# A change to a kernel

A Trainium2 kernel in raw Bass for eight cores. Each change is traced through the code before it is run; then its result is given, and at the end why.

## The inputs

From the reference program:

~~~python
D_MODEL = 1024
BATCH = 1
SEQ = 1024
DEPTH = 1
CTX_LEN = 256
GRID_W = 64
POOL_WIDTH = D_MODEL
POOL_GROUPS = 4
POOL_GROUP_DIM = POOL_WIDTH // POOL_GROUPS
POOL_WINDOWS = (2, 4, 8, 16)
N_HEADS = 16
QK_NOPE = 128
QK_ROPE = 64
V_DIM = 128
Q_LORA = 256
KV_LORA = 128
MLA_WIDTH = N_HEADS * V_DIM
ROPE_THETA = 10000.0
Q_BLOCK = 128
NORM_EPS = 1e-6
IN_SPLITS = (POOL_WIDTH, POOL_WIDTH, Q_LORA, KV_LORA + QK_ROPE, MLA_WIDTH, D_MODEL, D_MODEL)
IN_WIDTH = sum(IN_SPLITS)
kernel_name = "hybrid_pool_mla_prefix_dit_block"
_drawn_inputs = setup_inputs
def setup_inputs(seed: int = 0) -> dict:
    key = jax.random.key(seed)
    ks = jax.random.split(key, 20)
    f32 = jnp.float32
    n = lambda k, shape, s: jax.random.normal(k, shape, f32) * s
    return {
        "x": n(ks[0], (BATCH, SEQ, D_MODEL), 1.0),
        "c": n(ks[1], (BATCH, D_MODEL), 1.0),
        "ctx": n(ks[2], (BATCH, CTX_LEN, D_MODEL), 1.0),
        "c_ctx": n(ks[3], (D_MODEL,), 1.0),
        "ada_w": n(ks[4], (DEPTH, D_MODEL, 3 * D_MODEL), D_MODEL ** -0.5),
        "ada_b": n(ks[5], (DEPTH, 3 * D_MODEL), 0.02),
        "norm_g": 1.0 + n(ks[6], (DEPTH, D_MODEL), 0.05),
        "w_in": n(ks[7], (DEPTH, D_MODEL, IN_WIDTH), D_MODEL ** -0.5),
        "b_gate": n(ks[8], (DEPTH, 2 * D_MODEL), 0.02),
        "w_pool": n(ks[9], (DEPTH, POOL_GROUPS, POOL_GROUP_DIM, POOL_GROUP_DIM), POOL_GROUP_DIM ** -0.5),
        "pool_scale": 1.0 + n(ks[10], (DEPTH, POOL_WIDTH), 0.1),
        "q_norm_g": 1.0 + n(ks[11], (DEPTH, Q_LORA), 0.05),
        "w_qb": n(ks[12], (DEPTH, Q_LORA, N_HEADS * (QK_NOPE + QK_ROPE)), Q_LORA ** -0.5),
        "kv_norm_g": 1.0 + n(ks[13], (DEPTH, KV_LORA), 0.05),
        "w_kvb": n(ks[14], (DEPTH, KV_LORA, N_HEADS * (QK_NOPE + V_DIM)), KV_LORA ** -0.5),
        "w_proj_pool": n(ks[15], (DEPTH, POOL_WIDTH, D_MODEL), POOL_WIDTH ** -0.5),
        "w_proj_mla": n(ks[16], (DEPTH, MLA_WIDTH, D_MODEL), MLA_WIDTH ** -0.5),
        "w_out": n(ks[17], (DEPTH, D_MODEL, D_MODEL), D_MODEL ** -0.5),
        "final_g": 1.0 + n(ks[18], (D_MODEL,), 0.05),
    }
def setup_inputs(seed=0):
    import zlib
    import numpy as np
    out = dict(_drawn_inputs(seed))
    spreads = {}
    factors = {'ctx': 8.0,
     'ada_b': 4.093,
     'norm_g': 2.679,
     'b_gate': 8.0,
     'q_norm_g': 8.0,
     'kv_norm_g': 8.0}
    for name, (base, spread) in spreads.items():
        noise = np.random.default_rng([zlib.crc32(name.encode()), seed]).standard_normal(out[name].shape)
        drawn = base * np.exp(spread * noise) if base else spread * noise
        out[name] = __import__('jax').numpy.asarray(drawn.astype(out[name].dtype))
    for name, factor in factors.items():
        out[name] = (out[name] * factor).astype(out[name].dtype)
    return out
~~~

## The kernel

This version passes the check below. Parts that the changes do not touch are left out, as marked.

~~~python
from contextlib import ExitStack
import numpy as np
import concourse.bass as bass
from concourse import mybir
F32 = mybir.dt.float32
F32R = mybir.dt.float32r
BF16 = mybir.dt.bfloat16
ACT = mybir.ActivationFunctionType
ALU = mybir.AluOpType
AX_X = mybir.AxisListType.X
CORES = 8
P = 128
D = 1024
KT = D // P
SEQ = 1024
CTX = 256
XT = SEQ // P
CT = CTX // P
NKT = XT + CT
KEYS = NKT * P
BANK = 512
HEADS = 16
# ... lines 23 to 26 left out
ROPE = 64
RH = ROPE // 2
# ... lines 29 to 31 left out
KVL = 128
KVW = KVL + ROPE
WINDOWS = (2, 4, 8, 16)
GROUPS = len(WINDOWS)
GD = D // GROUPS
HALO = max(WINDOWS) // 2
LO_ROWS = 32
HALO_ROWS = 2 * LO_ROWS
QKT = KT // 4
# ... lines 41 to 50 left out
V_END = 43
PW = 2048
# ... lines 53 to 59 stand in the diff
STEP_UNITS = [[("gm", 0)], [("mix", 0), ("gp", 0)], [("gp", 1)], [("gm", 1)], [("pp", 0)], [("pp", 1)],
              [("mp", 0)], [("pm", 0), ("pm", 1)], [("gm", 2)], [("mp", 1)], [("gm", 3)], [("pm", 2)], [("pm", 3)],
# ... lines 62 to 64 left out
UNIT_PIECES = {"gm": 2, "gp": 2, "mp": 2, "mm": 2, "pp": 2, "pm": 1, "mix": 1, "wo": 4, "gate": 0}
RAW_KINDS = ("scale", "shift", "x", "qn", "qr", "kb", "mix", "gate")
# ... lines 67 to 73 stand in the diff
    pieces = list(FIRST_PIECES)
    for units in STEP_UNITS + [TAIL_UNITS]:
# ... lines 76 to 79 left out
    return pieces
PIECES = stream_order()
# ... lines 82 to 88 stand in the diff
def unit_pieces(unit):
    kind, n = unit
    return [(kind, n * UNIT_PIECES[kind] + j) for j in range(UNIT_PIECES[kind])]
def step_pieces(h):
    units = STEP_UNITS[h] if h < HEADS else TAIL_UNITS if h == HEADS else []
    pieces = [p for u in units for p in unit_pieces(u) if p in SPLIT_AT]
    if HALVED in units:
        del pieces[0]
# ... lines 97 to 103 stand in the diff
def lo_on_pool(p):
    return p in POOL_LOW
# ... lines 106 to 134 left out
W_USES = w_uses()
W_AT = {u: n for n, u in enumerate(W_USES)}
W_BANK = [(n + (n > W_AT["o", PAIRS - 1]) + (n > W_AT["pm", 6])) % 2 for n in range(len(W_USES))]
# ... lines 138 to 155 stand in the diff
ROW_AT = {r: n for n, r in enumerate(ROWS)}
TANH = [u for u in W_USES if u[0] in ("gm", "gp", "mp", "mm")]
# ... lines 158 to 165 left out
        self.engine, self.sem, self.n = engine, sem, 0
# ... lines 167 to 170 left out
def mm3(nc, out, ah, al, bh, bl, first, last):
    nc.tensor.matmul(out, ah, bh, start=first, stop=False)
    nc.tensor.matmul(out, ah, bl, start=False, stop=False)
    return nc.tensor.matmul(out, al, bh, start=False, stop=last)
def build_program(nc, k):
    with ExitStack() as ctx:
        def sb(name, shape, dt=F32, place=ctx):
            return place.enter_context(nc.sbuf_tensor(name, shape, dt))
        def sem(name):
            return ctx.enter_context(nc.semaphore(name))
        ident = sb("ident", [P, P])
        ones = sb("ones", [P, 1])
# ... lines 183 to 189 left out
        mod_shift = sb("mod_shift", [P, KT, 2])
        gain = sb("gain", [P, KT, 2])
        ssq = sb("ssq", [P, NKT + 1])
        rms = sb("rms", [P, NKT + 1])
        rstd = sb("rstd", [P, NKT + 1])
# ... lines 195 to 208 left out
        whi = sb("whi", [P, NH, PW], F32R)
# ... lines 210 to 220 stand in the diff
            xTH = sb("xTH", [P, XB, BANK], F32R, place)
# ... lines 222 to 230 left out
        ctokL = sb("ctokL", [P, NKT, KVL], F32R)
        with ExitStack() as place:
            wkv = sb("wkv", [P, KT, KVW], place=place)
            kv = sb("kv", [P, NKT, KVW], place=place)
            cn = sb("cn", [P, NKT, KVL], place=place)
            kr = sb("kr", [P, NKT, ROPE], place=place)
        qtH = sb("qtH", [P, HEADS, P], F32R)
        qtL = sb("qtL", [P, HEADS, P], F32R)
        q2T = sb("q2T", [P, HEADS, P], F32R)
        with ExitStack() as place:
            xr = sb("xr", [P, D], place=place)
            xh = sb("xh", [P, D], place=place)
        hTH = sb("hTH", [P, KT, P], F32R)
        hTL = sb("hTL", [P, KT, P], F32R)
        with ExitStack() as early:
            with ExitStack() as place:
                wx = sb("wx", [P, KT, 2, KVW], F32R, place)
# ... lines 248 to 250 left out
            with ExitStack() as place:
                q2 = sb("q2", [P, HEADS, 2, ROPE], F32R, place)
# ... lines 253 to 265 stand in the diff
            qnT = sb("qnT", [P, QLT, P], place=early)
            with ExitStack() as place:
# ... lines 268 to 299 left out
        psS = ctx.enter_context(nc.psum_tensor("psS", [P, 3 * BANK], F32))
        psT = [ctx.enter_context(nc.psum_tensor(f"psT{b}", [P, BANK], F32)) for b in range(2)]
        psO = ctx.enter_context(nc.psum_tensor("psO", [P, BANK], F32))
        psW = [ctx.enter_context(nc.psum_tensor(f"psW{b}", [P, BANK], F32)) for b in range(2)]
        const_in = sem("const_in")
        kv_in = sem("kv_in")
        halo_in = sem("halo_in")
        win_in = sem("win_in")
# ... lines 308 to 319 left out
        xh_zero = sem("xh_zero")
        ones_rdy = sem("ones_rdy")
        act_step = sem("act_step")
        dve_step = sem("dve_step")
# ... lines 324 to 329 left out
        rows_rdy = sem("rows_rdy")
        ada_ps = sem("ada_ps")
        scale_rdy = sem("scale_rdy")
        shift_rdy = sem("shift_rdy")
        wg_rdy = sem("wg_rdy")
        wgH_rdy = sem("wgH_rdy")
        wgL_rdy = sem("wgL_rdy")
        ssq_rdy = sem("ssq_rdy")
        rms_rdy = sem("rms_rdy")
# ... lines 339 to 358 stand in the diff
        lsq_rdy = sem("lsq_rdy")
# ... lines 360 to 395 left out
        def lo(p):
            return wlo[:, AT[p] % NR, :]
        def hi(p):
            return whi[:, SPLIT_AT[p] % NH, :]
# ... lines 400 to 427 left out
        def x_tile(t):
            return raw(("x", t // 2))[:, (t % 2) * D:(t % 2 + 1) * D]
# ... lines 430 to 436 left out
        def t_freed(n):
            return n + 1 - sum(1 for u in T_USES[:n + 1] if u[0] == "qn")
        def s_bank(b):
            return psS[:, b * BANK:(b + 1) * BANK]
        def end_bank(i):
# ... lines 442 to 455 stand in the diff
            for c in range(0, PW, step):
                cols = slice(c, c + step)
                last = engine.tensor_tensor(lo(p)[:, cols], raw(p)[:, cols], hi(p)[:, cols].bitcast(F32), ALU.subtract)
# ... lines 459 to 462 left out
        def _(sp):
            def piece(p):
                i = AT[p]
                if i >= NR:
# ... lines 467 to 473 stand in the diff
                        sp.wait_ge(gate_used, 2 * (j + 1))
                    else:
                        wait_used(sp, old)
                source = k.xk[p[1]] if p[0] == "x" else k.stream[STREAM_AT[p]]
                sp.dma_start(raw(p), source).then_inc(raw_in[i % NR], 16)
            def row_of(r):
                n = ROW_AT[r]
                if n == 0:
                    sp.wait_ge(hTL_rdy, 1)
                if n >= 2:
# ... lines 484 to 496 stand in the diff
                if p == ("gm", 2):
                    sp.wait_ge(l_ps, L_END)
                    sp.dma_start(wv[:], k.wv).then_inc(wv_in, 16)
# ... lines 500 to 504 left out
                if p == ("gate", 3):
                    wait_used(sp, ("pp", 3))
# ... lines 507 to 511 left out
            for c, half_rdy in enumerate((out0_rdy, out1_rdy)):
                sp.wait_ge(half_rdy, 1)
                cc = slice(c * BANK, (c + 1) * BANK)
                sp.dma_start(k.out[:, cc], resg[:, cc]).then_inc(out_done, 16)
            sp.wait_ge(out_done, 32)
        @block.gpsimd
        def _(pool):
            def low(p):
                if p in SPLIT_AT and lo_on_pool(p):
                    low_part(nc.gpsimd, p, POOL_PARTS).then_inc(lo_pool, 1)
# ... lines 522 to 527 stand in the diff
                q = slice(j * QKT, (j + 1) * QKT)
                nc.gpsimd.tensor_tensor(wg[:, q, :], wkv[:, q, :], gain[:, q, 1:2].to_broadcast([P, QKT, KVW]),
                                        ALU.mult).then_inc(wg_rdy, 1)
                pool.wait_ge(wg_rdy, 5 + j)
                nc.gpsimd.tensor_copy(wc[:, q, 0, :], wg[:, q, :]).then_inc(wgH_rdy, 1)
# ... lines 533 to 542 stand in the diff
            for t in range(0, NKT, 2):
                last = nc.gpsimd.tensor_tensor(ctokL[:, t:t + 2, :], cn[:, t:t + 2, :],
                                               ctokH[:, t:t + 2, :].bitcast(F32), ALU.subtract)
            last.then_inc(ctokL_rdy, 1)
            half = HEADS // 2
            pool.wait_ge(q2H_rdy, 1)
            nc.gpsimd.tensor_tensor(q2[:, 0:half, 1, :], qr[:, 0:half, :], q2[:, 0:half, 0, :].bitcast(F32),
                                    ALU.subtract).then_inc(q2L_rdy, 1)
# ... lines 551 to 555 left out
        def _(act):
            settle = Settled(act, act_step)
            def copy(out, x, scale=1.0):
                return nc.scalar.activation(out, x, ACT.Copy, scale=scale)
            def high(p):
# ... lines 561 to 564 left out
                copy(hi(p), raw(p)).then_inc(hi_rdy, 1)
            def ada_rows(m):
                act.wait_ge(rows_ps, m + 1)
                j = m % 4
                if m == 4:
                    act.wait_ge(ada_ps, 4)
                copy(ada_row[:, j * GD:(j + 1) * GD], s_bank(j % 2 if m < 4 else 2)[:, 0:GD]).then_inc(rows_rdy, 1)
            def turned_x(n):
                act.wait_ge(t_ps, n + 1)
# ... lines 574 to 590 stand in the diff
                copy(cTH[:, t0 * P:t1 * P], s_bank(u % 3)[:, 0:(t1 - t0) * P]).then_inc(l_act, 1)
            act.wait_ge(vt_in, 16)
            nc.scalar.activation(th_c[:].rearrange("p a j -> p j a"),
                                 vt[:, V_C:V_C + 2 * KT].rearrange("p (j a) -> p j a", j=2), ACT.Tanh, scale=0.5
# ... lines 595 to 608 stand in the diff
                    wait_raw(act, ("x", t // 2))
                    src = x_tile(t)
                else:
# ... lines 612 to 618 stand in the diff
                                     ).then_inc(ssq_rdy, 1)
            def root(t0, n, done):
                act.wait_ge(ssq_rdy, done)
# ... lines 622 to 632 stand in the diff
                turned_x(2 * t)
# ... lines 634 to 645 stand in the diff
            high(("u", 0))
            act.wait_ge(kvb_ps, 1)
            copy(kvrow[0:2, :], psO[0:2, 0:KVW]).then_inc(kvrow_rdy, 1)
            act.wait_ge(w_ps, W_AT["qa", 0] + 1)
# ... lines 650 to 656 stand in the diff
                copy(qnope[:, 4 * n:4 * n + 4, :], psT[T_AT["qn", n] % 2][:].rearrange("p (a n) -> p a n", n=P)
# ... lines 658 to 663 left out
            nc.scalar.activation(lrms[:], lss[:], ACT.Sqrt, scale=1.0 / KVL, bias=eps[:, 0:1]).then_inc(lrms_rdy, 1)
# ... lines 665 to 673 left out
            for u in range(L_KR, L_Q):
# ... lines 675 to 677 left out
                copy(k2L[:, t0 * P:(t0 + 2) * P], b[:, 2 * P:4 * P]).then_inc(l_act, 1)
            for n in range(HEADS // 4):
                if n == 1:
                    act.wait_ge(qr_rdy, 2)
                    copy(q2[:, :, 0, :], qr[:]).then_inc(q2H_rdy, 1)
                u = L_Q + n
                act.wait_ge(l_ps, u + 1)
# ... lines 685 to 691 stand in the diff
                    act.wait_ge(t_ps, T_PT + 3 * h)
                nc.scalar.activation(E[:], psS[:, 0:KEYS], ACT.Exp, bias=nmax[:, h:h + 1], accum_out=sums[:, h:h + 1]
# ... lines 694 to 729 left out
            for h in range(HEADS):
# ... lines 731 to 741 left out
                first = 0 if h == LATE_STEP else 2 if h == 1 else 1
# ... lines 743 to 780 left out
        def _(dve):
            settle = Settled(dve, dve_step)
            tt, stt, ts = nc.vector.tensor_tensor, nc.vector.scalar_tensor_tensor, nc.vector.tensor_scalar
            def sub_hi(out, x, h):
                return tt(out, x, h.bitcast(F32), ALU.subtract)
            def low(p):
                if p in SPLIT_AT and not lo_on_pool(p):
                    low_part(nc.vector, p).then_inc(lo_dve, 1)
# ... lines 789 to 802 left out
            def turned_x(n):
                dve.wait_ge(t_hi, n + 1)
                sub_hi(xTL[:, n % XB, :], psT[n % 2][:], xTH[:, n % XB, :]).then_inc(t_free, 1)
            def modulation(m):
                dve.wait_ge(ada_ps, m + 1)
                q = slice(m % 4 * QKT, (m % 4 + 1) * QKT)
                bias = (V_SC if m < 4 else V_SH) + m % 4 * QKT
                out = (mod_scale if m < 4 else mod_shift)[:, q, :]
                parts = turned_rows(m).rearrange("p (a j) -> p a j", j=2)
                step = stt(out=out, in0=parts, scalar=0.5,
                           in1=vt[:, bias:bias + QKT].unsqueeze(2).to_broadcast([P, QKT, 2]), op0=ALU.mult,
                           op1=ALU.add)
                if m >= 4:
                    step.then_inc(shift_rdy, 1)
                    return
                settle(step)
                ng = V_NG + m * QKT
                stt(out=gain[:, q, :], in0=out, scalar=1.0,
                    in1=vt[:, ng:ng + QKT].unsqueeze(2).to_broadcast([P, QKT, 2]), op0=ALU.add, op1=ALU.mult
                    ).then_inc(scale_rdy, 1)
                dve.wait_ge(scale_rdy, m + 1)
            def gained_weights(m):
                if m == 0:
                    dve.wait_ge(kv_in, 16)
                q = slice(m * QKT, (m + 1) * QKT)
                tt(wg[:, q, :], wkv[:, q, :], gain[:, q, 0:1].to_broadcast([P, QKT, KVW]), ALU.mult
                   ).then_inc(wg_rdy, 1)
            def gained_low(m):
# ... lines 831 to 882 stand in the diff
                turned_x(2 * t + 1)
                if t - 1 in SHIFT_AT:
# ... lines 885 to 907 stand in the diff
            dve.wait_ge(kvb_ps, 2)
            settle(nc.vector.tensor_copy(kvb[:].rearrange("p a n -> p (a n)"), s_bank(2)[:, 0:2 * KVW]))
            latents_of(NKT - 1)
            dve.wait_ge(w_ps, W_AT["qnT", 0] + 1)
# ... lines 912 to 918 stand in the diff
            def branch_in(g):
                dve.wait_ge(w_ps, W_AT["u", g] + 1)
                ts(pooled[:, g * GD:(g + 1) * GD], bank(("u", g))[:, 0:GD], cinv[:, g:g + 1], None, ALU.mult
                   ).then_inc(w_free, 1)
            dve.wait_ge(lsq_rdy, 1)
            nc.vector.tensor_reduce(lss[:], lsq[:], AX_X, ALU.add).then_inc(lss_rdy, 1)
# ... lines 925 to 930 left out
            first, second = kv[:, 0:XT, KVL:KVL + RH], kv[:, 0:XT, KVL + RH:KVW]
# ... lines 932 to 969 left out
            def query_rotary(n):
                dve.wait_ge(t_ps, T_AT["q2", n] + 1)
                nc.vector.tensor_copy(q2T[:, 4 * n:4 * n + 4, :],
                                      psT[T_AT["q2", n] % 2][:].rearrange("p (a n) -> p a n", n=P)).then_inc(t_free, 1)
            query_low(0)
            half = HEADS // 2
            dve.wait_ge(q2H_rdy, 1)
            sub_hi(q2[:, half:, 1, :], qr[:, half:, :], q2[:, half:, 0, :]).then_inc(q2L_rdy, 1)
# ... lines 978 to 980 left out
            query_rotary(1)
# ... lines 982 to 988 stand in the diff
                nc.vector.tensor_reduce(nmax[:, h:h + 1], psS[:, 0:KEYS], AX_X, ALU.max, negate=True
# ... lines 990 to 1135 left out
            ts(resg[:, 0:BANK], resg[:, 0:BANK], frms[:, 2:3], None, ALU.mult).then_inc(out0_rdy, 1)
        @block.tensor
        def _(pe):
            mm = nc.tensor.matmul
            def turn(out, x):
                return nc.tensor.transpose(out, x, ident[:])
            def w_bank(use):
                n = used_before(use)
                if n is not None:
# ... lines 1145 to 1152 stand in the diff
                        pe.wait_ge(t_free, t_freed(old))
                return psT[n % 2]
            def l_bank(u):
# ... lines 1156 to 1158 left out
                return s_bank(u % 3)
            def turn_rows(m):
# ... lines 1161 to 1168 stand in the diff
                              stop=True)
                last.then_inc(ada_ps, 1)
            def ada(m):
                p = ("scale" if m < 4 else "shift", m % 4)
                wait_raw(pe, p)
                if m == 0:
                    pe.wait_ge(cond32_rdy, 1)
                if m in (2, 3) or m > 4:
                    pe.wait_ge(rows_rdy, m - 1 if m < 4 else m)
                ps = s_bank(m % 2 if m < 4 else 2)
                for kt in range(KT):
                    q = slice(kt % QUADS * QUAD, (kt % QUADS + 1) * QUAD)
# ... lines 1181 to 1265 stand in the diff
            for kt in range(KT):
                last = mm(psO[0:2, 0:KVW], mod_shift[:, kt, :], wkv[:, kt, :], start=(kt == 0), stop=(kt == KT - 1))
# ... lines 1268 to 1270 left out
            pe.wait_ge(hTL_rdy, 1)
# ... lines 1272 to 1276 left out
            last.then_inc(w_ps, 1)
# ... lines 1278 to 1284 left out
            pe.wait_ge(w_free, W_AT["qa", 0] + 1)
# ... lines 1286 to 1297 stand in the diff
                    ps = l_bank(u)
# ... lines 1299 to 1302 left out
            pe.wait_ge(w_free, W_AT["qnT", 0] + 1)
# ... lines 1304 to 1346 left out
            for n in range(HEADS // 4):
                ps = t_bank(T_AT["q2", n])
                for i in range(4):
# ... lines 1350 to 1358 stand in the diff
                else:
                    pe.wait_ge(l_act, L_END)
                    pe.wait_ge(l_dve, l_dve_count(L_END - 1))
                    pe.wait_ge(t_free, t_freed(T_AT["q2", HEADS // 4 - 1]))
# ... lines 1363 to 1514 left out
def rope_tables():
    half = ROPE // 2
# ... lines 1517 to 1522 left out
def windows(core):
    own = np.arange(core * P, (core + 1) * P)
    halo = np.concatenate([own[0] - HALO + np.arange(HALO), own[-1] + 1 + np.arange(HALO)])
    win = np.zeros((P, 2, GROUPS, P), np.float32)
# ... lines 1527 to 1539 left out
def kernel(x, c, ctx, c_ctx, ada_w, ada_b, norm_g, w_in, b_gate, w_pool, pool_scale, q_norm_g, w_qb,
# ... lines 1541 to 1558 left out
            return feature_tiles(ada_w, 0, KT, {"shift": 0, "scale": D}[kind] + j * GD, GD)
# ... lines 1560 to 1594 left out
    for core in range(CORES):
        order = [(core + i) % XT for i in range(XT)]
        tiles = [x[t * P:(t + 1) * P] for t in order] + [ctx[t * P:(t + 1) * P] for t in range(CT)]
        xh = np.zeros((HALO_ROWS, D), np.float32)
# ... lines 1599 to 1605 left out
        win, cinv = windows(core)
# ... lines 1607 to 1618 left out
~~~

## The check

Each version is built for the chip and then run in the instruction-level simulator with its race detector on. The run must end, and the outputs must be finite and agree with the reference within bounds. A version can fail by a data race, a semaphore race, a deadlock, NaN or inf, wrong values, a read of memory that it has not written, or a refusal by the build. The simulator fills memory that was never written with NaN and refuses most reads of bytes that still belong to an earlier tile. The race detector takes semaphore waits and drains, with what follows from them, as order. Queue order serves between TensorE's matmuls and transposes, except in the row-tile case below; on another engine it does not order a compute instruction's write after an earlier compute instruction's read, whatever the distance. It also counts as data races, when nothing orders them, two engines on one PSUM bank and 32-partition quadrant, reads included; two matmuls from different row tiles of one tiling mode into one bank and quadrant; and two Pool instructions in which different Q7 cores both read or both write the same 16 partitions, the cores being counted from each operand's start partition. A wait on an engine's compute instruction covers its earlier compute instructions. Most reads of SBUF or PSUM bytes last written under another tensor's name are refused, padding included.

## Change 1, to the kernel above

~~~diff
--- before.py
+++ after.py
@@ -53,7 +53,8 @@
 NR = 5
 NH = 4
 WARM_UP = 14
-WARM_BETWEEN = (8, 8, 8, 12)
+WARM_TOKENS = (24, 20)
+WARM_SCALE = 8
 XB = 4
 QUADS, QUAD = 4, P // 4
 POOL_PARTS = 4
@@ -67,7 +68,7 @@
 GATE_AFTER = {("gm", 3): 0, ("pm", 2): 1, ("pm", 3): 2, ("mm", 0): 3}
 GATE_STEPS = (11, 12, 13, 14)
 LATE_STEP = 12
-FIRST_PIECES = [("scale", 0), ("scale", 1), ("scale", 2), ("scale", 3), ("x", 0), ("x", 1), ("shift", 0), ("x", 2),
+FIRST_PIECES = [("x", 0), ("scale", 0), ("scale", 1), ("scale", 2), ("scale", 3), ("x", 1), ("shift", 0), ("x", 2),
                 ("shift", 1), ("x", 3), ("shift", 2), ("x", 4), ("shift", 3), ("qa", 0), ("u", 0), ("qn", 0),
                 ("qn", 1), ("qr", 0), ("u", 1), ("kb", 0), ("u", 2), ("u", 3)]
 def stream_order():
@@ -82,7 +83,7 @@
 AT = {p: i for i, p in enumerate(PIECES)}
 SPLIT = [p for p in PIECES if p[0] not in RAW_KINDS]
 SPLIT_AT = {p: j for j, p in enumerate(SPLIT)}
-HIGH_AFTER = {9: [("qa", 0)]}
+HIGH_AFTER = {NKT - 1: [("qa", 0)]}
 HALVES = [p for p in PIECES if p[0] in ("gm", "gp", "mp", "mm", "pp", "wo") and p[1] % UNIT_PIECES[p[0]] < (
     2 if p[0] == "wo" else 1)]
 HALF_AT = {p: n for n, p in enumerate(HALVES)}
@@ -97,7 +98,7 @@
     if h + 1 < HEADS and HALVED in STEP_UNITS[h + 1]:
         pieces.append(unit_pieces(HALVED)[0])
     return pieces
-POOL_LOW = {("qa", 0), ("u", 0), ("u", 1), ("u", 2)}
+POOL_LOW = {("u", 0), ("u", 1), ("u", 2)}
 for _h in range(HEADS):
     POOL_LOW.update(step_pieces(_h)[0::2])
 POOL_LOW.update([("mm", 3), ("pm", 6), ("wo", 0), ("wo", 1)])
@@ -138,18 +139,17 @@
 def used_before(use):
     n = W_AT[use]
     return max((i for i in range(n) if W_BANK[i] == W_BANK[n]), default=None)
-T_USES = [("x", n) for n in range(2 * NKT)] + [("win", n) for n in range(4)]
+T_USES = [("x", n) for n in range(2 * NKT)]
 T_USES += [("qn", n) for n in range(HEADS // 4)] + [("q2", n) for n in range(HEADS // 4)]
 T_AT = {u: n for n, u in enumerate(T_USES)}
 T_PT = len(T_USES)
-T_ELSEWHERE = [T_AT["win", n] for n in (2, 3)]
 PT_CHUNKS = ((0, 4), (4, 8), (8, NKT))
 LATENT_CHUNKS = PT_CHUNKS
 L_KR = len(LATENT_CHUNKS)
 L_Q = L_KR + NKT // 2
 L_END = L_Q + HEADS // 4
-SHIFT_AT = (3, 5, 7, 9)
-HALO_AT = 7
+SHIFT_AT = (4, 6, 8, 9)
+SQUARES = [0, NKT] + list(range(1, NKT))
 END_PARTS = ((0, BANK), (BANK, BANK + BANK // 2), (BANK + BANK // 2, D))
 S_CHUNKS = ((0, 512), (512, 1024), (1024, KEYS))
 ROWS = [("mix", 0), ("mix", 1), ("mp", 0), ("mp", 1), ("mm", 0), ("mm", 1)]
@@ -210,11 +210,11 @@
         with ExitStack() as place:
             qnope = sb("qnope", [P, HEADS, P], place=place)
         wv = sb("wv", [P, HEADS, VD])
+        with ExitStack() as place:
+            hT = sb("hT", [P, KT, P], place=place)
         pooled = sb("pooled", [P, D])
         with ExitStack() as place:
             ada_row = sb("ada_row", [P, D], place=place)
-        with ExitStack() as place:
-            hT = sb("hT", [P, KT, P], place=place)
         row = sb("row", [P, 2, BANK])
         with ExitStack() as place:
             wc = sb("wc", [P, KT, 2, KVW], F32R, place)
@@ -253,13 +253,19 @@
             sb("wx_place", [P, 2 * KT * KVW], place=early)
             with ExitStack() as place:
                 wg = sb("wg", [P, KT, KVW], place=place)
-            gtH = sb("gtH", [P, 2, KT, P], F32R, early)
-            gtL = sb("gtL", [P, 2, KT, P], F32R, early)
+            with ExitStack() as place:
+                ws = sb("ws", [P, GROUPS, KT, P], place=place)
+            gtH1 = sb("gtH1", [P, 2, KT, P], F32R, early)
+            gtL1 = sb("gtL1", [P, 2, KT, P], F32R, early)
             th_c = sb("th_c", [P, KT, 2], place=early)
-            xrH = sb("xrH", [P, D], F32R, early)
-            xrL = sb("xrL", [P, D], F32R, early)
-            xhH = sb("xhH", [P, D], F32R, early)
-            win = sb("win", [P, 2, GROUPS * P], F32R, early)
+            with ExitStack() as place:
+                xrH = sb("xrH", [P, D], F32R, place)
+                xrL = sb("xrL", [P, D], F32R, place)
+                xhH = sb("xhH", [P, D], F32R, place)
+                win = sb("win", [P, 2, GROUPS * P], F32R, place)
+            gtH0 = sb("gtH0", [P, 2, KT, P], F32R, early)
+            gtL0 = sb("gtL0", [P, 2, KT, P], F32R, early)
+            gtH, gtL = (gtH0, gtH1), (gtL0, gtL1)
             with ExitStack() as place:
                 kvb = sb("kvb", [P, 2, KVW], place=place)
             qr = sb("qr", [P, HEADS, ROPE], place=early)
@@ -339,20 +345,25 @@
         xr_rdy = sem("xr_rdy")
         xrH_rdy = sem("xrH_rdy")
         xrL_rdy = sem("xrL_rdy")
+        xh_rdy = sem("xh_rdy")
+        xhH_rdy = sem("xhH_rdy")
         xhL_rdy = sem("xhL_rdy")
         t_ps = sem("t_ps")
         t_hi = sem("t_hi")
         t_free = sem("t_free")
         qn_free = sem("qn_free")
         win_ps = sem("win_ps")
-        win_free = sem("win_free")
+        win_act = sem("win_act")
+        win_dve = sem("win_dve")
+        own_ps = sem("own_ps")
+        own_free = sem("own_free")
         w_ps = sem("w_ps")
         w_free = sem("w_free")
-        hT_ps = sem("hT_ps")
         hT_rdy = sem("hT_rdy")
         hTH_rdy = sem("hTH_rdy")
         hTL_rdy = sem("hTL_rdy")
         gtH_rdy = sem("gtH_rdy")
+        gtL_rdy = sem("gtL_rdy")
         kvb_ps = sem("kvb_ps")
         kvrow_rdy = sem("kvrow_rdy")
         kv_rdy = sem("kv_rdy")
@@ -442,14 +453,9 @@
             c0, c1 = END_PARTS[i]
             return s_bank(i)[:, 0:c1 - c0]
         def turned_rows(m):
-            place = (psO[:], psW[0][:], psW[1][:], s_bank(2))[m] if m < 4 else psO[:]
-            return place[:, 0:2 * QKT]
-        def window_bank(n):
-            if n in (2, 3):
-                return s_bank(n % 2)
-            return (psW if n in (4, 5) else psT)[n % 2][:]
-        def window_sums(n, kt):
-            return window_bank(n)[:, kt % 2 * 2 * P:(kt % 2 + 1) * 2 * P].rearrange("p (g n) -> p g n", g=2)
+            return psO[:, m * 2 * QKT:(m + 1) * 2 * QKT]
+        def window_sums(kt):
+            return psW[kt % 2][:].rearrange("p (g n) -> p g n", g=GROUPS)
         def low_part(engine, p, parts=1):
             engine.wait_ge(hi_rdy, SPLIT_AT[p] + 1)
             step = PW // parts
@@ -467,7 +473,7 @@
                     kind, j = old = PIECES[i - NR]
                     if kind == "x":
                         sp.wait_ge(t_ps, 4 * (j + 1))
-                        sp.wait_ge(ssq_rdy, 2 * (j + 1) + (2 * j > HALO_AT))
+                        sp.wait_ge(ssq_rdy, 2 * j + 3)
                         if j == 0:
                             sp.wait_ge(xr_rdy, 1)
                     elif kind == "gate":
@@ -484,13 +490,12 @@
                     sp.wait_ge(w_free, W_AT[ROWS[n - 2]] + 1)
                 sp.dma_start(row[:, n % 2, :], k.rows[n:n + 1, :].to_broadcast([P, BANK])).then_inc(row_in[n % 2], 16)
             sp.dma_start(vt[:], k.vt).then_inc(vt_in, 16)
+            sp.dma_start(ident[:], k.ident).then_inc(const_in, 16)
             for p in PIECES:
-                if p == ("scale", 1):
-                    sp.dma_start(ident[:], k.ident).then_inc(const_in, 16)
-                if p == ("x", 0):
+                if p == ("scale", 0):
+                    sp.dma_start(xh[0:HALO_ROWS, :], k.xh).then_inc(halo_in, 16)
+                if p == ("scale", 2):
                     sp.dma_start(wkv[:], k.wkv).then_inc(kv_in, 16)
-                if p == ("x", 4):
-                    sp.dma_start(xh[0:HALO_ROWS, :], k.xh).then_inc(halo_in, 16)
                 if p == ("qr", 0):
                     sp.dma_start(kcs[:], k.kcs).then_inc(tab_in, 16)
                     sp.dma_start(cinv[:], k.cinv).then_inc(tab_in, 16)
@@ -522,6 +527,8 @@
             nc.gpsimd.memset(ones[:], 1.0).then_inc(ones_rdy, 1)
             pool.wait_ge(ones_rdy, 1)
             nc.gpsimd.memset(xhH[HALO_ROWS:P, :].bitcast(F32), 0.0).then_inc(xh_zero, 1)
+            pool.wait_ge(const_in, 16)
+            pool.dma_start(win[:], k.win).then_inc(win_in, 16)
             pool.wait_ge(xh_zero, 1)
             pool.wait_ge(wgL_rdy, 4)
             for j in range(4):
@@ -533,10 +540,6 @@
                 pool.wait_ge(wgH_rdy, 5 + j)
                 nc.gpsimd.tensor_tensor(wc[:, q, 1, :], wg[:, q, :], wc[:, q, 0, :].bitcast(F32), ALU.subtract
                                         ).then_inc(wgL_rdy, 1)
-            pool.wait_ge(xrH_rdy, 1)
-            pool.dma_start(win[:], k.win).then_inc(win_in, 16)
-            nc.gpsimd.tensor_tensor(xrL[:], xr[:], xrH[:].bitcast(F32), ALU.subtract).then_inc(xrL_rdy, 1)
-            low(("qa", 0))
             low(("u", 0))
             low(("u", 1))
             pool.wait_ge(ctokH_rdy, 1)
@@ -574,17 +577,17 @@
                 if n >= XB:
                     act.wait_ge(w_ps, (n - XB) // 2 + 1)
                 copy(xTH[:, n % XB, :], psT[n % 2][:]).then_inc(t_hi, 1)
-            def windowed(pair):
-                for n in range(4 * pair, 4 * pair + 4):
-                    if pair:
-                        act.wait_ge(win_ps, n - 3)
-                    else:
-                        act.wait_ge(t_ps, T_AT["win", n] + 1)
-                    if pair and n == 4:
-                        act.wait_ge(w_ps, W_AT["u", 1] + 1)
-                    for kt in (n % 4 * 2, n % 4 * 2 + 1):
-                        nc.scalar.activation(gtH[:, :, kt, :], window_sums(n, kt), ACT.Identity, scale=gain[:, kt, 0:1]
-                                             ).then_inc(gtH_rdy, 1)
+            def window_out(kt):
+                act.wait_ge(win_ps, kt + 1)
+                copy(ws[:, :, kt, :], window_sums(kt)).then_inc(win_act, 1)
+            def gained_window(pair, kt):
+                if pair == 0:
+                    act.wait_ge(win_act, KT // 2)
+                    act.wait_ge(win_dve, KT // 2)
+                else:
+                    act.wait_ge(gtL_rdy, KT)
+                nc.scalar.activation(gtH[pair][:, :, kt, :], ws[:, 2 * pair:2 * pair + 2, kt, :], ACT.Identity,
+                                     scale=gain[:, kt, 0:1]).then_inc(gtH_rdy, 1)
             def latents_out(u):
                 act.wait_ge(l_ps, u + 1)
                 t0, t1 = LATENT_CHUNKS[u]
@@ -595,14 +598,6 @@
                                  ).then_inc(th_c_rdy, 1)
             act.wait_ge(eps_rdy, 1)
             nc.scalar.activation(frms[:, 2:3], eps[:], ACT.Sqrt)
-            for j in range(4):
-                ada_rows(j)
-            for j in range(4):
-                act.wait_ge(wg_rdy, j + 1)
-                q = slice(j * QKT, (j + 1) * QKT)
-                copy(wx[:, q, 0, :], wg[:, q, :]).then_inc(wgH_rdy, 1)
-            turned_x(0)
-            turned_x(1)
             def square(t):
                 rows = P
                 if t < NKT:
@@ -612,7 +607,7 @@
                     act.wait_ge(halo_in, 16)
                     rows = HALO_ROWS
                     src = xh[0:rows, :]
-                n = t + (t > HALO_AT) if t < NKT else HALO_AT + 1
+                n = SQUARES.index(t)
                 if n:
                     act.wait_ge(ssq_rdy, n)
                 nc.scalar.activation(junk[0:rows, :], src, ACT.Square, accum_out=ssq[0:rows, t:t + 1]
@@ -622,11 +617,37 @@
                 rows = P if t0 < NKT else HALO_ROWS
                 nc.scalar.activation(rms[0:rows, t0:t0 + n], ssq[0:rows, t0:t0 + n], ACT.Sqrt, scale=1.0 / D,
                                      bias=eps[0:rows, 0:1]).then_inc(rms_rdy, 1)
+            def weights_high(j):
+                act.wait_ge(wg_rdy, j + 1)
+                q = slice(j * QKT, (j + 1) * QKT)
+                copy(wx[:, q, 0, :], wg[:, q, :]).then_inc(wgH_rdy, 1)
+            square(0)
+            root(0, 1, 1)
+            turned_x(0)
+            square(NKT)
+            root(NKT, 1, 2)
+            act.wait_ge(xr_rdy, 1)
+            copy(xrH[:], xr[:]).then_inc(xrH_rdy, 1)
+            rows = slice(0, HALO_ROWS)
+            act.wait_ge(xh_rdy, 1)
+            copy(xhH[rows, :], xh[rows, :]).then_inc(xhH_rdy, 1)
+            turned_x(1)
+            window_out(0)
             turned_x(2)
+            window_out(2)
+            square(1)
+            root(1, 1, 3)
+            ada_rows(0)
             turned_x(3)
-            square(0)
-            square(1)
-            root(0, 2, 2)
+            window_out(4)
+            ada_rows(1)
+            window_out(6)
+            weights_high(0)
+            weights_high(1)
+            ada_rows(2)
+            weights_high(2)
+            ada_rows(3)
+            weights_high(3)
             for t in range(2, NKT):
                 if t in SHIFT_AT:
                     ada_rows(4 + SHIFT_AT.index(t))
@@ -634,12 +655,12 @@
                 turned_x(2 * t + 1)
                 square(t)
                 if t % 2:
-                    root(t - 1, 2, t + 1 + (t > HALO_AT))
-                if t == HALO_AT:
-                    square(NKT)
-                    root(NKT, 1, t + 2)
+                    root(t - 1, 2, t + 2)
+                if t > 2:
+                    gained_window(0, t - 3)
                 for p in HIGH_AFTER.get(t, ()):
                     high(p)
+            gained_window(0, KT - 1)
             act.wait_ge(xrL_rdy, 1)
             act.wait_ge(hT_rdy, 1)
             copy(hTH[:], hT[:]).then_inc(hTH_rdy, 1)
@@ -650,7 +671,6 @@
             settle(nc.scalar.activation(junk[:, 0:QL], bank(("qa", 0))[:, 0:QL], ACT.Square, accum_out=qss[:, 0:1]))
             nc.scalar.activation(qss[:, 1:2], qss[:, 0:1], ACT.Sqrt, scale=1.0 / QL, bias=eps[:, 0:1]
                                  ).then_inc(qrms_rdy, 1)
-            windowed(0)
             high(("u", 1))
             def query(n):
                 act.wait_ge(t_ps, T_AT["qn", n] + 1)
@@ -685,7 +705,8 @@
                 nc.scalar.activation(qtH[:, 4 * n:4 * n + 4, :], s_bank(u % 3).rearrange("p (a n) -> p a n", a=4),
                                      ACT.Identity, scale=vt[:, V_KG:V_KG + 1]).then_inc(l_act, 1)
             high(("u", 3))
-            windowed(1)
+            for kt in range(KT):
+                gained_window(1, kt)
             def exponent(h):
                 act.wait_ge(nmax_rdy, h + 1)
                 if h:
@@ -831,52 +852,72 @@
                 q = slice(m * QKT, (m + 1) * QKT)
                 dve.wait_ge(wgH_rdy, m + 1)
                 sub_hi(wx[:, q, 1, :], wg[:, q, :], wx[:, q, 0, :]).then_inc(wgL_rdy, 1)
-            for j in range(4):
-                modulation(j)
-            for j in range(4):
-                gained_weights(j)
-                if j:
-                    gained_low(j - 1)
-            gained_low(3)
-            turned_x(0)
-            turned_x(1)
             def latents_of(t):
                 dve.wait_ge(w_ps, W_AT["kv", t] + 1)
                 ps = bank(("kv", t))
                 settle(ts(kv[:, t, :], ps[:, 0:KVW], rstd[:, t:t + 1], None, ALU.mult))
                 stt(out=kv[:, t, :], in0=ps[:, KVW:2 * KVW], scalar=rstd[:, t:t + 1], in1=kv[:, t, :], op0=ALU.mult,
                     op1=ALU.add).then_inc(w_free, 1)
-            def windowed(pair):
-                for n in range(4 * pair, 4 * pair + 4):
-                    dve.wait_ge(gtH_rdy, 2 * n + 2)
-                    for kt in (n % 4 * 2, n % 4 * 2 + 1):
-                        last = stt(out=gtL[:, :, kt, :], in0=window_sums(n, kt), scalar=gain[:, kt, 0:1],
-                                   in1=gtH[:, :, kt, :].bitcast(F32), op0=ALU.mult, op1=ALU.subtract)
-                    last.then_inc(win_free if pair else t_free, 1)
+            def window_out(kt):
+                dve.wait_ge(win_ps, kt + 1)
+                nc.vector.tensor_copy(ws[:, :, kt, :], window_sums(kt)).then_inc(win_dve, 1)
+            def gained_window(pair, kt):
+                dve.wait_ge(gtH_rdy, pair * KT + kt + 1)
+                stt(out=gtL[pair][:, :, kt, :], in0=ws[:, 2 * pair:2 * pair + 2, kt, :], scalar=gain[:, kt, 0:1],
+                    in1=gtH[pair][:, :, kt, :].bitcast(F32), op0=ALU.mult, op1=ALU.subtract).then_inc(gtL_rdy, 1)
+            def own_out(n):
+                dve.wait_ge(own_ps, n + 1)
+                nc.vector.tensor_copy(hT[:, 4 * n:4 * n + 4, :], psT[n][:].rearrange("p (a n) -> p a n", n=P)
+                                      ).then_inc(own_free, 1)
             def own_tokens(j):
                 dve.wait_ge(shift_rdy, j + 1)
-                if j == 0:
-                    dve.wait_ge(hT_ps, 1)
                 for kt in range(j * QKT, (j + 1) * QKT):
-                    last = ts(hT[:, kt, :], psS[:, kt * P:(kt + 1) * P], gain[:, kt, 0:1], mod_shift[:, kt, 0:1],
-                              ALU.mult, ALU.add)
+                    last = ts(hT[:, kt, :], hT[:, kt, :], gain[:, kt, 0:1], mod_shift[:, kt, 0:1], ALU.mult, ALU.add)
                 if j == 3:
                     last.then_inc(hT_rdy, 1)
             def inverse_rms(t0, n):
                 rows = P if t0 < NKT else HALO_ROWS
                 settle(nc.vector.reciprocal(rstd[0:rows, t0:t0 + n], rms[0:rows, t0:t0 + n]))
+            def weights(m):
+                modulation(m)
+                gained_weights(m)
+                gained_low(m)
+            dve.wait_ge(rms_rdy, 1)
+            inverse_rms(0, 1)
+            ts(xr[:], x_tile(0), rstd[:, 0:1], None, ALU.mult).then_inc(xr_rdy, 1)
+            turned_x(0)
+            rows = slice(0, HALO_ROWS)
+            dve.wait_ge(rms_rdy, 2)
+            inverse_rms(NKT, 1)
+            ts(xh[rows, :], xh[rows, :], rstd[rows, NKT:NKT + 1], None, ALU.mult).then_inc(xh_rdy, 1)
+            dve.wait_ge(xr_rdy, 1)
+            dve.wait_ge(xrH_rdy, 1)
+            sub_hi(xrL[:], xr[:], xrH[:]).then_inc(xrL_rdy, 1)
+            r = slice(LO_ROWS, HALO_ROWS)
+            dve.wait_ge(xhH_rdy, 1)
+            sub_hi(xhH[r, :], xh[r, :], xhH[r, :]).then_inc(xhL_rdy, 1)
+            turned_x(1)
+            window_out(1)
             turned_x(2)
+            window_out(3)
             turned_x(3)
-            dve.wait_ge(rms_rdy, 1)
-            inverse_rms(0, 2)
+            window_out(5)
+            weights(0)
+            window_out(7)
+            own_out(0)
+            own_out(1)
+            weights(1)
+            dve.wait_ge(rms_rdy, 3)
+            inverse_rms(1, 1)
+            weights(2)
+            weights(3)
             latents_of(0)
-            ts(xr[:], x_tile(0), rstd[:, 0:1], None, ALU.mult).then_inc(xr_rdy, 1)
-            dve.wait_ge(xr_rdy, 1)
-            nc.vector.tensor_copy(xrH[:], xr[:]).then_inc(xrH_rdy, 1)
+            latents_of(1)
+            dve.wait_ge(own_free, 2)
             for t in range(2, NKT):
-                if t > 2:
+                if t > 3:
                     if t % 2 == 0:
-                        dve.wait_ge(rms_rdy, t // 2)
+                        dve.wait_ge(rms_rdy, t // 2 + 2)
                         inverse_rms(t - 2, 2)
                     latents_of(t - 2)
                 turned_x(2 * t)
@@ -885,23 +926,18 @@
                     j = SHIFT_AT.index(t - 1)
                     modulation(4 + j)
                     own_tokens(j)
-                if t == HALO_AT + 1:
-                    rows = slice(0, HALO_ROWS)
-                    dve.wait_ge(rms_rdy, NKT // 2)
-                    inverse_rms(NKT, 1)
-                    settle(ts(xh[rows, :], xh[rows, :], rstd[rows, NKT:NKT + 1], None, ALU.mult))
-                    settle(nc.vector.tensor_copy(xhH[rows, :], xh[rows, :]))
-                    r = slice(LO_ROWS, HALO_ROWS)
-                    sub_hi(xhH[r, :], xh[r, :], xhH[r, :]).then_inc(xhL_rdy, 1)
-                for p in HIGH_AFTER.get(t, ()):
-                    low(p)
+                if t > 3:
+                    gained_window(0, t - 4)
             modulation(7)
             own_tokens(3)
-            dve.wait_ge(rms_rdy, NKT // 2 + 1)
+            low(("qa", 0))
+            dve.wait_ge(hTH_rdy, 1)
+            sub_hi(hTL[:], hT[:], hTH[:]).then_inc(hTL_rdy, 1)
+            dve.wait_ge(rms_rdy, NKT // 2 + 2)
             inverse_rms(NKT - 2, 2)
             latents_of(NKT - 2)
-            dve.wait_ge(hTH_rdy, 1)
-            sub_hi(hTL[:], hT[:], hTH[:]).then_inc(hTL_rdy, 1)
+            gained_window(0, KT - 2)
+            gained_window(0, KT - 1)
             dve.wait_ge(qrms_rdy, 1)
             settle(nc.vector.reciprocal(qss[:, 2:3], qss[:, 1:2]))
             ts(qn[:], bank(("qa", 0))[:, 0:QL], qss[:, 2:3], None, ALU.mult).then_inc(w_free, 1)
@@ -912,7 +948,6 @@
             for i in range(QLT):
                 last = ts(qnT[:, i, :], bank(("qnT", 0))[:, i * P:(i + 1) * P], qgs[:, i:i + 1], None, ALU.mult)
             last.then_inc(w_free, 1)
-            windowed(0)
             dve.wait_ge(w_free, W_AT["kv", NKT - 1] + 1)
             tt(kv[:, 0:XT, :], kv[:, 0:XT, :], kvb[:, 0:1, :].to_broadcast([P, XT, KVW]), ALU.add)
             tt(kv[:, XT:, :], kv[:, XT:, :], kvb[:, 1:2, :].to_broadcast([P, CT, KVW]), ALU.add).then_inc(kv_rdy, 1)
@@ -982,7 +1017,8 @@
             query_low(3)
             query_rotary(2)
             query_rotary(3)
-            windowed(1)
+            for kt in range(KT):
+                gained_window(1, kt)
             low(("u", 3))
             def maximum(h):
                 dve.wait_ge(s_ps, h + 1)
@@ -1145,8 +1181,10 @@
                     pe.wait_ge(w_free, n + 1)
                 return bank(use)
             def t_bank(n):
-                if n >= 2:
-                    old = n - 4 if n - 2 in T_ELSEWHERE else n - 2
+                if n in (4, 5):
+                    pe.wait_ge(own_free, n - 3)
+                elif n >= 2:
+                    old = n - 2
                     if old < T_PT and T_USES[old][0] == "qn":
                         pe.wait_ge(qn_free, T_USES[old][1] + 1)
                     else:
@@ -1161,8 +1199,6 @@
                 pe.wait_ge(rows_rdy, m + 1)
                 if m == 0:
                     pe.wait_ge(pick_rdy, 1)
-                if m > 4:
-                    pe.wait_ge(shift_rdy, m - 4)
                 for i in range(QKT):
                     o = m % 4 * QKT + i
                     last = mm(turned_rows(m)[:, 2 * i:2 * (i + 1)], ada_row[:, o * P:(o + 1) * P], pick[:], start=True,
@@ -1181,85 +1217,103 @@
                     last = mm(ps[q, 0:GD], cond32[:, kt, :], raw(p)[:, kt * GD:(kt + 1) * GD], start=(kt < QUADS),
                               stop=(kt >= KT - QUADS))
                 last.then_inc(rows_ps, 1)
-                if 0 < m < 4:
-                    turn_rows(m - 1)
             def warm(n):
                 for _ in range(n):
-                    mm(psT[1][:, 0:P], ones[:].to_broadcast([P, P]), ones[:].to_broadcast([P, P]), start=True,
+                    mm(psO[:, P:2 * P], ones[:].to_broadcast([P, P]), ones[:].to_broadcast([P, P]), start=True,
                        stop=True)
             pe.wait_ge(ones_rdy, 1)
             warm(WARM_UP)
-            for m in range(4):
-                ada(m)
-                warm(WARM_BETWEEN[m])
-            def latents_of(t):
-                if t:
+            def latents_of(t, tiles=range(KT)):
+                if t > 1:
                     pe.wait_ge(wgL_rdy, 4 if t < XT else 8)
                 pe.wait_ge(t_free, 2 * t + 2)
                 w = wx if t < XT else wc
                 ps = w_bank(("kv", t))
-                for kt in range(KT):
-                    if t == 0 and kt % QKT == 0:
+                for kt in tiles:
+                    if t < 2 and kt % QKT == 0:
                         pe.wait_ge(wgL_rdy, kt // QKT + 1)
                     b, f = (2 * t + kt // 4) % XB, slice(kt % 4 * P, (kt % 4 + 1) * P)
                     mm(ps[:, 0:2 * KVW], xTH[:, b, f], w[:, kt].rearrange("p a n -> p (a n)"), start=(kt == 0),
                        stop=False)
                     last = mm(ps[:, 0:KVW], xTL[:, b, f], w[:, kt, 0, :], start=False, stop=(kt == KT - 1))
-                last.then_inc(w_ps, 1)
-            def turn_tokens(t):
+                if KT - 1 in tiles:
+                    last.then_inc(w_ps, 1)
+            def turn_tokens(t, halves=range(2)):
                 wait_raw(pe, ("x", t // 2))
-                for half in range(2):
+                for half in halves:
                     ps = t_bank(2 * t + half)
                     for f in range(4):
                         kt = 4 * half + f
                         last = turn(ps[:, f * P:(f + 1) * P], x_tile(t)[:, kt * P:(kt + 1) * P])
                     last.then_inc(t_ps, 1)
+            def window(kt):
+                if kt == 0:
+                    pe.wait_ge(win_in, 16)
+                    pe.wait_ge(xrL_rdy, 1)
+                    pe.wait_ge(xh_zero, 1)
+                    pe.wait_ge(xhL_rdy, 1)
+                if kt > 1:
+                    pe.wait_ge(win_dve if kt % 2 else win_act, kt // 2)
+                c, ps = slice(kt * P, (kt + 1) * P), psW[kt % 2]
+                mm(ps[:], xrH[:, c], win[:, 0, :], start=True, stop=False)
+                mm(ps[:], xrL[:, c], win[:, 0, :], start=False, stop=False)
+                mm(ps[:], xhH[:, c], win[:, 1, :], start=False, stop=True).then_inc(win_ps, 1)
+            def turn_own(n):
+                pe.wait_ge(t_free, n + 3)
+                for f in range(4):
+                    kt = 4 * n + f
+                    last = turn(psT[n][:, f * P:(f + 1) * P], xr[:, kt * P:(kt + 1) * P])
+                last.then_inc(own_ps, 1)
             pe.wait_ge(const_in, 16)
             turn_tokens(0)
+            warm(WARM_TOKENS[0])
+            turn_tokens(1, range(0, 1))
+            warm(WARM_TOKENS[1])
+            for kt in range(4):
+                window(kt)
+            ada(0)
+            turn_tokens(1, range(1, 2))
+            window(4)
+            window(5)
+            ada(1)
+            turn_rows(0)
+            window(6)
+            window(7)
+            turn_rows(1)
+            turn_own(0)
+            turn_own(1)
+            warm(WARM_SCALE)
+            ada(2)
+            warm(WARM_SCALE)
+            turn_rows(2)
+            warm(WARM_SCALE)
+            ada(3)
+            pe.wait_ge(win_act, KT // 2)
+            pe.wait_ge(win_dve, KT // 2)
+            latents_of(0, range(0, 2))
             turn_rows(3)
-            turn_tokens(1)
+            latents_of(0, range(2, 6))
+            latents_of(1, range(0, 6))
+            latents_of(0, range(6, KT))
+            latents_of(1, range(6, KT))
             for t in range(2, NKT):
-                latents_of(t - 2)
+                if t > 3:
+                    latents_of(t - 2)
                 if t in SHIFT_AT:
                     ada(4 + SHIFT_AT.index(t))
                 if t - 1 in SHIFT_AT:
                     turn_rows(4 + SHIFT_AT.index(t - 1))
-                if t == 4:
-                    pe.wait_ge(xr_rdy, 1)
-                    for kt in range(KT):
-                        last = turn(psS[:, kt * P:(kt + 1) * P], xr[:, kt * P:(kt + 1) * P])
-                    last.then_inc(hT_ps, 1)
                 turn_tokens(t)
             turn_rows(7)
             latents_of(NKT - 2)
-            def windowed(n):
-                pair = n // 4
-                if n in (0, 1):
-                    t_bank(T_AT["win", n])
-                if n == 4:
-                    pe.wait_ge(w_free, W_AT["qr", 1] + 1)
-                if n in (6, 7):
-                    pe.wait_ge(t_free, t_freed(T_AT["q2", n - 4]))
-                ps = window_bank(n)
-                for i in range(2):
-                    kt = n % 4 * 2 + i
-                    c, q = slice(kt * P, (kt + 1) * P), slice(2 * pair * P, 2 * (pair + 1) * P)
-                    out = ps[:, 2 * i * P:2 * (i + 1) * P]
-                    mm(out, xrH[:, c], win[:, 0, q], start=True, stop=False)
-                    mm(out, xrL[:, c], win[:, 0, q], start=False, stop=False)
-                    last = mm(out, xhH[:, c], win[:, 1, q], start=False, stop=True)
-                last.then_inc(win_ps if pair else t_ps, 1)
             def branch_in(g):
                 p = ("u", g)
                 wait_lo(pe, p)
-                if g < 2:
-                    pe.wait_ge(t_free, T_AT["win", 3] + 1)
-                else:
-                    pe.wait_ge(win_free, 4)
+                pe.wait_ge(gtL_rdy, KT * (g // 2 + 1))
                 ps = w_bank(p)
                 for kt in range(KT):
                     w = slice(kt * GD, (kt + 1) * GD)
-                    last = mm3(nc, ps[:, 0:GD], gtH[:, g % 2, kt, :], gtL[:, g % 2, kt, :], hi(p)[:, w], lo(p)[:, w],
+                    last = mm3(nc, ps[:, 0:GD], gtH[g // 2][:, g % 2, kt, :], gtL[g // 2][:, g % 2, kt, :], hi(p)[:, w], lo(p)[:, w],
                                kt == 0, kt == KT - 1)
                 last.then_inc(w_ps, 1)
             pe.wait_ge(shift_rdy, 4)
@@ -1286,12 +1340,6 @@
             for i in range(QLT):
                 last = turn(ps[:, i * P:(i + 1) * P], qn[:, i * P:(i + 1) * P])
             last.then_inc(w_ps, 1)
-            pe.wait_ge(xrL_rdy, 1)
-            pe.wait_ge(xhL_rdy, 1)
-            pe.wait_ge(xh_zero, 1)
-            pe.wait_ge(win_in, 16)
-            for n in range(4):
-                windowed(n)
             def turn_latents():
                 pe.wait_ge(cn_rdy, 1)
                 for u in range(L_KR):
@@ -1350,9 +1398,6 @@
                     last = turn(ps[:, i * P:(i + 1) * P],
                                 q2[:, 4 * n + i, :, :].rearrange("p a b -> p (a b)").bitcast(F32))
                 last.then_inc(t_ps, 1)
-                if n % 2:
-                    windowed(n + 3)
-                    windowed(n + 4)
             def scores(h):
                 if h:
                     pe.wait_ge(e_rdy, h)
~~~

### Trace

Step 1, hunks in order. They cover:
- Warm-up constants, piece order (x0 first), `HIGH_AFTER`, and `POOL_LOW` without qa.
- `T_USES` loses "win"; `SHIFT_AT` is (4, 6, 8, 9); `SQUARES` is new.
- SBUF layout: `hT` sits before `pooled`; `ws` is new after `wg`; `gtH`/`gtL` become two pairs; `xrH`, `xrL`, `xhH` and `win` are temporary.
- New semaphores.
- `turned_rows` goes to `psO` for every m; `window_sums` goes to `psW`.
- SP waits and load order; Pool loads `win` early.
- Act: `window_out`, `gained_window`, reordered start.
- DVE: the same, plus `own_out` and `weights`.
- PE: `t_bank` own-token waits, the `shift_rdy` wait removed from `turn_rows`, `warm` on `psO`, `window`, `turn_own`, new schedule, new `branch_in` waits.

Step 2, `hT` before `pooled`. `hT` is 8*128*4 = 4096 bytes, and `pooled` takes the same bytes once that place closes. `pooled` is written in DVE `branch_in` after `w_ps` of u. PE reaches that work after `pe.wait_ge(hTL_rdy, 1)`, and `hTL` is computed from `hT` after `hTH_rdy`. The readers of `hT` are therefore done. This closes at `hTL_rdy`.

Step 3, `xrH`, `xrL`, `xhH` and `win` under `gtH0`/`gtL0`. Each set is 16384 bytes. The only readers of the first set on PE are the `window(kt)` matmuls. `gained_window(0, kt)` on Act waits `win_act` 4 and `win_dve` 4, that is, all eight window copies, each of which waited `win_ps`. The DVE write to `gtL0` waits `gtH_rdy`. Closed.

Step 4, transposes in `psT`. Token turns n = 0..3 alternate banks; n = 2 waits `t_free` 1 and n = 3 waits 2. `turn_own(0)` waits `t_free` 3, so bank 0 was released by n = 2; `turn_own(1)` waits 4. Then n = 4, 5 wait `own_free` 1, 2, and n = 6 waits `t_free` 5. The counts agree with one increment per DVE `turned_x`. No gap here.

Step 5, `psW`. `window(2)` waits `win_act` 1, `window(3)` waits `win_dve` 1, and `window(7)` waits `win_dve` 3 (copies 1, 3, 5). Before `latents_of(0)` uses `psW`, PE waits 4 and 4. Even kt is copied only by Act, odd only by DVE. Closed.

Step 6, `psO`. Old code spread m = 0..3 over `psO`, `psW[0]`, `psW[1]` and `s_bank(2)`, and for m > 4 PE waited `shift_rdy` m - 4. New:
`return psO[:, m * 2 * QKT:(m + 1) * 2 * QKT]`.
With QKT = 2, m takes fp32 columns 4m..4m+3: disjoint columns, but one 2 KiB bank, on all 128 partitions. The Trainium skill's PSUM page says a TensorE write and a VectorE read on one bank and quadrant collide even at disjoint columns. Is each DVE read ordered before the next PE write?

First trip. PE `turn_rows(0)` writes columns 0..3 and sets `ada_ps` to 1. DVE `modulation(0)` waits `ada_ps` 1, and its `stt` reads `turned_rows(0)`. PE goes on: `window(6)` waits `win_act` 3, `window(7)` waits `win_dve` 3, then `turn_rows(1)` waits `rows_rdy` 2 and writes `psO` columns 4..7.

Candidates for an order:
- `win_dve` 3 comes from DVE `window_out(5)`, which stands before `weights(0)` in the DVE queue, so it says nothing about `modulation(0)`.
- `win_act` 3 is Act `window_out(4)`, which waits only `win_ps` and follows `ada_rows(0)`.
- `rows_rdy` 2 is Act `ada_rows(1)`. It waits `rows_ps` 2 and follows `turned_x(3)` and `window_out(4)`. Act first waits on weights in `weights_high(0)` (`wg_rdy` 1), which stands after `ada_rows(1)` and `window_out(6)`.

So no semaphore path leads from the `modulation(0)` read to the `turn_rows(1)` write.

Middle trip, `turn_rows(2)`: `rows_rdy` 3 comes after `weights_high(1)`, hence `wg_rdy` 2, so `modulation(0)` and `modulation(1)` are finished. That one is ordered; m = 3 likewise through `weights_high(2)`.

Step 7, `warm` on `psO[:, P:2 * P]`. After `turn_rows(1)`, PE runs `turn_own(0)` and `turn_own(1)`, waiting only `t_free` 3 and 4, then `warm(WARM_SCALE)`. DVE `turned_x(3)` supplies `t_free` 4 and also precedes `weights(0)`. The warm matmuls write the same bank while DVE may read it in `modulation(0)` or `modulation(1)`. This is a second instance of the conflict.

Step 8, last trips, m >= 4. With the `shift_rdy` wait gone, PE at t = 7 does `latents_of(5)` (`t_free` 12, from DVE `turned_x(11)` at t = 5) and then `turn_rows(5)`. DVE `modulation(4)` stands after that `turned_x(11)`. The printed waits give no order there either.

Step 9, `ws` against `wg`. The `with` around `wg` has closed, so `ws` (16384 bytes) begins where `wg` (8*192*4 = 6144 bytes) began; `wx_place` and the other pairs rely on the same reuse. `gtL1` over `ws` groups 2 and 3 is exact and in place, element onto element, and `gtH1` covers groups 0 and 1, which `gtL_rdy` 8 has released. But is `wg` finished before `ws` is filled? Act `window_out(0)` writes `ws` kt 0, in groups 0 and 1 at bytes 0..511 and 4096..4607. Then DVE `gained_weights(0)` writes `wg[:, 0:2, :]`, bytes 0..1535, and later quarters reach 6143. At t = 3 Act `gained_window(0, 0)` reads `ws[:, 0:2, 0, :]`, bytes last written as `wg`. Pool also rewrites `wg` after `wgL_rdy` 4, unordered with this read. That is a second fault, and it comes later than step 6, since that read stands at t = 3.

Step 10, remaining places. `SQUARES.index(t)` gives 0 for t = 0, 1 for the halo and t + 1 otherwise. SP's `ssq_rdy` 2j + 3 for piece j covers tile 2j + 1, whose square makes the count 2j + 3. `root(1, 1, 3)` and DVE `rms_rdy` 3 agree, and `t // 2 + 2` at t = 4 gives 4, after `root(2, 2, 5)`. `xhH` rows 64..127 come from Pool's memset, awaited by `xh_zero`. `branch_in` waits `gtL_rdy` 8 and 16. These close.

Step 11, weighing. The `psO` conflict between DVE `modulation(0)` and PE `turn_rows(1)` is unordered on every schedule and is met during the scale phase. The `ws`/`wg` overlap is equally certain but is read only at t = 3, and would show as a refused read or a further race. The expected first failure is a data race on the `psO` bank.

Verdict before the run: it fails with a data race (chance of passing: 4 in 100).

### Result

The version failed with a data race.

~~~text
PsumBankConflict: PSUM bank conflict (core 0): PE WRITE(psO) and the earlier DVE READ(psO) both use PSUM bank 5, partitions 0-31, and nothing orders them: the earlier instruction is DVE instruction #21 and engine PE is only synchronized with DVE instructions through #20.
Prior Instruction I-987 : DVE TensorScalarPtr wait:S[ada_ps]>=1 out=[dt.float32@mod_scale_set:[[16, 128], [1, 4]]] in=[dt.float32@psO_set:[[512, 128], [1, 4]], 0.5, dt.float32@vt_set+16:[[43, 128], [1, 2], [0, 2]]] op0=AluOpType.mult reverse0=False op1=AluOpType.add reverse1=False apply_transpose=False is_tensor_scalar_addr=False is_scalar_tensor_tensor=True is_tensor_tensor_scan=False negate_second_output=False  update:S[dve_step]++1
Current Instruction I-1756 :  PE Matmult wait:S[rows_rdy]>=2 out=[dt.float32@psO_set+4:[[512, 128], [1, 2]]] in=[dt.float32@pick_set:[[2, 128], [1, 2]], dt.float32@ada_row_set+256:[[1024, 128], [1, 128]]] start_tensor_calc=True stop_tensor_calc=True tile_size=(128, 128) tile_position=(0, 0) 
~~~

## Trying a fix

Step 6 found it: DVE #21, PE's known #20 and `rows_rdy` 2 in the message are `modulation(0)` against `turn_rows(1)`. A repair can release `psO` through `scale_rdy` or `shift_rdy`, move step 7's warm matmuls off that bank, and part step 9's `wg` from `ws`.

~~~diff
--- before.py
+++ after.py
@@ -209,4 +209,6 @@
         whi = sb("whi", [P, NH, PW], F32R)
         with ExitStack() as place:
+            wg = sb("wg", [P, KT, KVW], place=place)
+        with ExitStack() as place:
             qnope = sb("qnope", [P, HEADS, P], place=place)
         wv = sb("wv", [P, HEADS, VD])
@@ -252,6 +254,4 @@
                 q2 = sb("q2", [P, HEADS, 2, ROPE], F32R, place)
             sb("wx_place", [P, 2 * KT * KVW], place=early)
-            with ExitStack() as place:
-                wg = sb("wg", [P, KT, KVW], place=place)
             with ExitStack() as place:
                 ws = sb("ws", [P, GROUPS, KT, P], place=place)
@@ -1200,4 +1200,8 @@
                 if m == 0:
                     pe.wait_ge(pick_rdy, 1)
+                elif m <= 4:
+                    pe.wait_ge(scale_rdy, m)
+                else:
+                    pe.wait_ge(shift_rdy, m - 4)
                 for i in range(QKT):
                     o = m % 4 * QKT + i
@@ -1220,5 +1224,5 @@
             def warm(n):
                 for _ in range(n):
-                    mm(psO[:, P:2 * P], ones[:].to_broadcast([P, P]), ones[:].to_broadcast([P, P]), start=True,
+                    mm(s_bank(2)[:, 0:P], ones[:].to_broadcast([P, P]), ones[:].to_broadcast([P, P]), start=True,
                        stop=True)
             pe.wait_ge(ones_rdy, 1)
~~~

Each `turn_rows` now follows the previous modulation's read, and DVE reaches that read without the later PE write, so no cycle arises. `s_bank(2)` is idle until `ada(4)`. `wg` takes 6144 of the 8192 bytes of `qnope`, whose first write follows PE's `wgL_rdy` 8 wait, so the total stays. The risk is an unprinted tenant under `ws` or `qnope`, or another hidden fault in the new schedule; passing is somewhat likelier than not. Chance of passing: 69 in 100.

The patched version passed the check.

The run confirms the three mends together, in the simulator and not on a chip: the waits in `turn_rows`, `warm` on `s_bank(2)`, and `wg` placed ahead of `qnope`. None was run alone, so neither the bank move nor the `wg` move is proven needed. The patch cures the fault. The new waits add an order only at m = 1 and at m > 4. At m = 2 and 3 they repeat what `rows_rdy` already supplies through Act's `wg_rdy` waits, and at m = 4 what `wgL_rdy` 4 supplies.

## Why change 1 failed

The deciding rule, in the message and on the Trainium skill's PSUM page, is bank × quadrant: disjoint columns give no protection. Before the change, m = 0..3 were spread over `psO`, `psW[0]`, `psW[1]` and `s_bank(2)`, and the `shift_rdy` wait protected m > 4.

On a chip, overlapping accesses raise `PSUM_COLLISION` and give the reader wrong data, so the missing order is a real hazard there.

The trace in hindsight. The forecast of the failure was right, by the reported cause. Step 6 decided it, and its order of events holds.

Step 7's `warm` conflict and step 8's late turns were not reported, since the check stopped earlier; the patched version moves the one and restores the wait for the other. Step 9's second fault was not reported either. Its sizes recount, `wg` 6144 bytes and `ws` 16384, but it rests on the two starting at one address; the patched version parts them, and no run shows what the check would have said of the overlap. Steps 2 and 3 lean on placement that only the printed `ExitStack` order shows.

To carry over. When small matmul outputs are gathered into disjoint columns of one PSUM bank, check that each of their writes is ordered against every access by another engine to the same bank and quadrant, whether that access comes before or after it. Count filler matmuls too.
